# A change to a kernel

A Trainium2 kernel in Tile. Each change is traced through the code before it is run; then its result is given, and at the end why.

## The inputs

From the reference program:

~~~python
D_MODEL = 2048
BATCH = 1
SEQ = 256
DEPTH = 2
N_MIXERS = 2
N_META = 16
FNET_GROUPS = 8
SSD_EXPAND = 2
D_INNER = SSD_EXPAND * D_MODEL
SSD_HEAD_DIM = 64
SSD_HEADS = D_INNER // SSD_HEAD_DIM
SSD_GROUPS = 8
SSD_STATE = 128
CONV_WIDTH = 5
CHUNK = 256
GN = SSD_GROUPS * SSD_STATE
CONV_DIM = D_INNER + 2 * GN
D_IN_PROJ = D_INNER + CONV_DIM + 2 * SSD_HEADS
D_FF = (((8 * D_MODEL + 2) // 3 + 255) // 256) * 256
N_FNET = (DEPTH + 1) // 2
N_SSD = DEPTH // 2
EPS = 1e-6
kernel_name = "hybrid_fnet_ssd_meta_encoder"
_drawn_inputs = setup_inputs
def setup_inputs(seed: int = 0) -> dict:
    key = jax.random.key(seed)
    ks = jax.random.split(key, 18)
    f32 = jnp.float32
    nrm = lambda k, shape, s: jax.random.normal(k, shape, f32) * s
    dt0 = jnp.exp(jax.random.uniform(ks[9], (N_SSD, 2, SSD_HEADS), f32, math.log(1e-3), math.log(1e-1)))
    return {
        "x": nrm(ks[0], (BATCH, SEQ, D_MODEL), 1.0),
        "meta_tokens": nrm(ks[1], (N_META, D_MODEL), 1.0),
        "norm_mix_w": 1.0 + nrm(ks[2], (DEPTH, D_MODEL), 0.02),
        "norm_ffn_w": 1.0 + nrm(ks[3], (DEPTH, D_MODEL), 0.02),
        "norm_final_w": 1.0 + nrm(ks[4], (D_MODEL,), 0.02),
        "fnet_w_out": nrm(ks[5], (N_FNET, D_MODEL, D_MODEL), D_MODEL ** -0.5),
        "ssd_w_in": nrm(ks[6], (N_SSD, D_MODEL, D_IN_PROJ), D_MODEL ** -0.5),
        "ssd_conv_w": nrm(ks[7], (N_SSD, CONV_WIDTH, CONV_DIM), CONV_WIDTH ** -0.5),
        "ssd_conv_b": nrm(ks[8], (N_SSD, CONV_DIM), 0.01),
        "ssd_dt_bias": dt0 + jnp.log(-jnp.expm1(-dt0)),
        "ssd_a_log": jnp.log(jax.random.uniform(ks[10], (N_SSD, 2, SSD_HEADS), f32, 1.0, 16.0)),
        "ssd_d": 1.0 + nrm(ks[11], (N_SSD, SSD_HEADS), 0.02),
        "ssd_norm_w": 1.0 + nrm(ks[12], (N_SSD, D_INNER), 0.02),
        "ssd_w_out": nrm(ks[13], (N_SSD, D_INNER, D_MODEL), D_INNER ** -0.5),
        "ffn_w_gate": nrm(ks[14], (DEPTH, D_MODEL, D_FF), D_MODEL ** -0.5),
        "ffn_w_up": nrm(ks[15], (DEPTH, D_MODEL, D_FF), D_MODEL ** -0.5),
        "ffn_w_down": nrm(ks[16], (DEPTH, D_FF, D_MODEL), D_FF ** -0.5),
    }
def setup_inputs(seed=0):
    import zlib
    import numpy as np
    out = dict(_drawn_inputs(seed))
    spreads = {}
    factors = {'norm_ffn_w': 3.086,
     'norm_final_w': 2.862,
     'ssd_conv_b': 5.805,
     'ssd_d': 8.0,
     'ssd_norm_w': 4.537}
    for name, (base, spread) in spreads.items():
        noise = np.random.default_rng([zlib.crc32(name.encode()), seed]).standard_normal(out[name].shape)
        drawn = base * np.exp(spread * noise) if base else spread * noise
        out[name] = __import__('jax').numpy.asarray(drawn.astype(out[name].dtype))
    for name, factor in factors.items():
        out[name] = (out[name] * factor).astype(out[name].dtype)
    return out
~~~

## The kernel

This version passes the check below.

~~~python
from contextlib import ExitStack
import numpy as np
import concourse.bacc as bacc
import concourse.bass as bass
import concourse.tile as tile
from concourse import mybir
from concourse._compat import with_exitstack
from concourse.bass_utils import run_bass_kernel_spmd
F32 = mybir.dt.float32
F32R = mybir.dt.float32r
I32 = mybir.dt.int32
AF = mybir.ActivationFunctionType
ALU = mybir.AluOpType
PSUM = bass.MemoryType.PSUM
DRAM = bass.MemoryType.DRAM
P = 128
D = 2048
NB = D // P
NM = 16
S = 256
L = NM + S
FG = 8
FD = D // FG
NK = L // 2 + 1
DI = 4096
HD = 64
H = 64
G = 8
HG = H // G
NST = 128
DFF = 5632
NF = DFF // P
EPS = 1e-6
CA = (NM, NM + P)
CB = (NM + P, L)
ZC, XC, BC, CC, TC = 0, DI, 2 * DI, 2 * DI + G * NST, 2 * DI + 2 * G * NST
NRAW, NSP = 3, 4
HC = 8
NEG = -1.0e30
@with_exitstack
def encoder(ctx: ExitStack, tc: tile.TileContext, I, out):
    nc = tc.nc
    V, SC, GP, PE = nc.vector, nc.scalar, nc.gpsimd, nc.tensor
    const = ctx.enter_context(tc.tile_pool(name="const", bufs=1))
    wpool = ctx.enter_context(tc.tile_pool(name="wpool", bufs=1))
    pmm = ctx.enter_context(tc.tile_pool(name="pmm", bufs=4, space=PSUM))
    ptp = ctx.enter_context(tc.tile_pool(name="ptp", bufs=4, space=PSUM))
    dram = ctx.enter_context(tc.tile_pool(name="dram", bufs=1, space=DRAM))
    def mmtile():
        return pmm.tile([P, 512], F32, tag="mm", name="mm")
    def tptile():
        return ptp.tile([P, 512], F32, tag="tp", name="tp")
    hT = const.tile([P, NB, L], F32, name="hT")
    gh = const.tile([P, NB, L], F32R, name="gh")
    gl = const.tile([P, NB, L], F32R, name="gl")
    ident = const.tile([P, P], F32, name="ident")
    ones = const.tile([P, P], F32, name="ones")
    cols = const.tile([P, 4 * P], F32, name="cols")
    rbc = const.tile([P, L], F32, name="rbc")
    ssq = const.tile([P, L], F32, name="ssq")
    def col(i):
        return cols[:, i : i + 1]
    def wmix(i, b):
        return col(i * NB + b)
    def wffn(i, b):
        return col(32 + i * NB + b)
    def weights(src, k0, nk, c0, ncol):
        w = wpool.tile([P, nk, ncol], F32, tag="w", name="w", bufs=NRAW)
        nc.sync.dma_start(
            w, src[k0 * P : (k0 + nk) * P, c0 : c0 + ncol].rearrange("(k p) c -> p k c", p=P)
        )
        parts = []
        n = min(nk, 1024 // ncol)
        for k in range(0, nk, n):
            ks = slice(k, k + n)
            wh = wpool.tile([P, n, ncol], F32R, tag="wh", name="wh", bufs=NSP)
            SC.copy(wh, w[:, ks, :])
            wl = wpool.tile([P, n, ncol], F32R, tag="wl", name="wl", bufs=NSP)
            V.tensor_tensor(out=wl, in0=w[:, ks, :], in1=wh.bitcast(F32), op=ALU.subtract)
            parts.append((wh, wl))
        return parts
    def mm3(ps, lhs, rhs, start, stop):
        PE.matmul(ps, lhs[0], rhs[0], start=start, stop=False)
        PE.matmul(ps, lhs[0], rhs[1], start=False, stop=False)
        PE.matmul(ps, lhs[1], rhs[0], start=False, stop=stop)
    def wsl(u, k, c0=0, n=P):
        each = u[0][0].shape[1]
        return tuple(x[:, k % each, c0 : c0 + n] for x in u[k // each])
    def gsl(k, a, b=L):
        return gh[:, k, a:b], gl[:, k, a:b]
    def gemm_in(src, c0, lo):
        n = L - lo
        pss = [mmtile(), mmtile()]
        for k0 in (0, 8):
            u = weights(src, k0, 8, c0, 256)
            for k in range(8):
                for j in range(2):
                    mm3(pss[j][:, :n], wsl(u, k, j * P), gsl(k0 + k, lo), k0 + k == 0, k0 + k == NB - 1)
        return pss
    def rsqrt(pool, x, shape, tag, eng=V):
        yi = pool.tile(shape, I32, tag=tag + "i", name=tag + "i")
        t = pool.tile(shape, F32, tag=tag + "t", name=tag + "t")
        y = pool.tile(shape, F32, tag=tag + "y", name=tag + "y")
        V.tensor_scalar(out=yi, in0=x.bitcast(I32), scalar1=1, scalar2=None, op0=ALU.logical_shift_right)
        V.tensor_scalar(out=y.bitcast(I32), in0=yi, scalar1=-1.0, scalar2=float(0x5F3759DF),
                        op0=ALU.mult, op1=ALU.add)
        for it in range(3):
            eng.tensor_tensor(out=t, in0=y, in1=y, op=ALU.mult)
            eng.tensor_tensor(out=t, in0=t, in1=x, op=ALU.mult)
            eng.tensor_scalar(out=t, in0=t, scalar1=-0.5, scalar2=1.5, op0=ALU.mult, op1=ALU.add)
            eng.tensor_tensor(out=y, in0=t, in1=y, op=ALU.mult)
        return y
    npool = ctx.enter_context(tc.tile_pool(name="npool", bufs=1))
    def norm_block(b, wcol, lo):
        SC.activation(gh[:, b, lo:], hT[:, b, lo:], AF.Identity, bias=0.0, scale=wcol)
        V.scalar_tensor_tensor(out=gl[:, b, lo:], in0=hT[:, b, lo:], scalar=wcol,
                               in1=gh[:, b, lo:].bitcast(F32), op0=ALU.mult, op1=ALU.subtract)
        if b == 0:
            SC.activation(ssq[:, lo:], hT[:, b, lo:], AF.Square)
        else:
            sq = npool.tile([P, L], F32, tag="sq", name="sq", bufs=1)
            SC.activation(sq[:, lo:], hT[:, b, lo:], AF.Square)
            GP.tensor_tensor(out=ssq[:, lo:], in0=ssq[:, lo:], in1=sq[:, lo:], op=ALU.add)
    def norm_scale(lo):
        ps = tptile()
        PE.matmul(ps[:, : L - lo], ones, ssq[:, lo:], start=True, stop=True)
        x = npool.tile([P, L], F32, tag="nx", name="nx")
        V.tensor_scalar(out=x[:, lo:], in0=ps[:, : L - lo], scalar1=1.0 / D, scalar2=EPS,
                        op0=ALU.mult, op1=ALU.add)
        yi = npool.tile([P, L], I32, tag="nyi", name="nyi")
        t = npool.tile([P, L], F32, tag="nyi", name="nt")
        y = rbc
        V.tensor_scalar(out=yi[:, lo:], in0=x[:, lo:].bitcast(I32), scalar1=1, scalar2=None,
                        op0=ALU.logical_shift_right)
        V.tensor_scalar(out=y[:, lo:].bitcast(I32), in0=yi[:, lo:], scalar1=-1.0, scalar2=float(0x5F3759DF),
                        op0=ALU.mult, op1=ALU.add)
        for it in range(3):
            V.tensor_tensor(out=t[:, lo:], in0=y[:, lo:], in1=y[:, lo:], op=ALU.mult)
            V.scalar_tensor_tensor(out=t[:, lo:], in0=t[:, lo:], scalar=-0.5, in1=x[:, lo:],
                                   op0=ALU.mult, op1=ALU.mult)
            V.scalar_tensor_tensor(out=y[:, lo:], in0=t[:, lo:], scalar=1.5, in1=y[:, lo:],
                                   op0=ALU.add, op1=ALU.mult)
    with ExitStack() as fx:
        early = fx.enter_context(tc.tile_pool(name="early", bufs=1))
        xA = early.tile([P, D], F32, name="xA")
        xB = early.tile([P, D], F32, name="xB")
        xM = early.tile([NM, D], F32, name="xM")
        tok = early.tile([P, 2, 2 * NK], F32, name="tok")
        tokM = early.tile([NM, 2 * NK], F32, name="tokM")
        feat = early.tile([P, 2, 2, FD], F32, name="feat")
        rows = early.tile([P, 4, P], F32, name="rows")
        vT = early.tile([P, NB, 2 * NK], F32, name="vT")
        fh = early.tile([P, NB, L], F32R, name="fh")
        fl = early.tile([P, NB, L], F32R, name="fl")
        xin = I["x"][0]
        nc.sync.dma_start(xM, I["meta_tokens"])
        nc.sync.dma_start(xA, xin[0:P])
        for q in range(2):
            cs = slice(q * 1024, (q + 1) * 1024)
            nc.sync.dma_start(xB[:, cs], xin[P : 2 * P, cs])
        SC.dma_start(ident, I["c_ident"])
        nc.sync.dma_start(tok, I["c_tok"])
        nc.sync.dma_start(tokM, I["c_tokm"])
        nc.sync.dma_start(rows, I["vectors"].rearrange("(i r) p -> r i p", r=P))
        GP.dma_start(feat, I["c_feat"])
        V.memset(ones, 1.0)
        ms3 = early.tile([P, 3], F32, name="ms3")
        V.memset(ms3, 1.0)
        sst = early.tile([P, 2], F32, name="sst")
        junk = vT.rearrange("p b k -> p (b k)")[:, :D]
        SC.activation(junk[:NM], xM, AF.Square, accum_out=sst[:NM, 0:1])
        SC.activation(junk, xA, AF.Square, accum_out=sst[:, 1:2])
        V.tensor_scalar(out=ms3[:NM, 0:1], in0=sst[:NM, 0:1], scalar1=1.0 / D, scalar2=None, op0=ALU.mult)
        V.tensor_scalar(out=ms3[:, 1:2], in0=sst[:, 1:2], scalar1=1.0 / D, scalar2=None, op0=ALU.mult)
        bst = early.tile([P, 4, 6], F32, name="bst")
        for q in range(4):
            V.bn_stats(out=bst[:, q, :], in_=xB[:, q * 512 : (q + 1) * 512])
        mv = early.tile([P, 2], F32, name="mv")
        V.bn_aggr(out=mv, in_=bst)
        V.scalar_tensor_tensor(out=ms3[:, 2:3], in0=mv[:, 0:1], scalar=mv[:, 0:1], in1=mv[:, 1:2],
                               op0=ALU.mult, op1=ALU.add)
        V.tensor_scalar(out=ms3, in0=ms3, scalar1=EPS, scalar2=None, op0=ALU.add)
        r3 = rsqrt(early, ms3, [P, 3], "r3")
        V.tensor_scalar(out=tokM, in0=tokM, scalar1=r3[:NM, 0:1], scalar2=None, op0=ALU.mult)
        V.tensor_scalar(out=tok[:, 0, :], in0=tok[:, 0, :], scalar1=r3[:, 1:2], scalar2=None, op0=ALU.mult)
        V.tensor_scalar(out=tok[:, 1, :], in0=tok[:, 1, :], scalar1=r3[:, 2:3], scalar2=None, op0=ALU.mult)
        for b in range(NB):
            bs = slice(b * P, (b + 1) * P)
            ps = mmtile()
            PE.transpose(ps[:, 0:NM], xM[:, bs], ident[:NM, :NM])
            PE.transpose(ps[:, CA[0] : CA[1]], xA[:, bs], ident)
            PE.transpose(ps[:, CB[0] : CB[1]], xB[:, bs], ident)
            SC.copy(hT[:, b, :], ps[:, :L])
        ps = tptile()
        for i in range(4):
            PE.transpose(ps[:, i * P : (i + 1) * P], rows[:, i, :], ident)
        SC.copy(cols, ps)
        for b in range(NB):
            bs = slice(b * P, (b + 1) * P)
            ps = mmtile()
            PE.matmul(ps[:, : 2 * NK], xM[:, bs], tokM, start=True, stop=False)
            PE.matmul(ps[:, : 2 * NK], xA[:, bs], tok[:, 0, :], start=False, stop=False)
            PE.matmul(ps[:, : 2 * NK], xB[:, bs], tok[:, 1, :], start=False, stop=True)
            if b % 2:
                SC.activation(vT[:, b, :], ps[:, : 2 * NK], AF.Identity, bias=0.0, scale=wmix(0, b))
            else:
                V.tensor_scalar(out=vT[:, b, :], in0=ps[:, : 2 * NK], scalar1=wmix(0, b), scalar2=None,
                                op0=ALU.mult)
        v4 = vT.rearrange("p (u b) k -> p u b k", b=2)
        fh4 = fh.rearrange("p (u b) t -> p u b t", b=2)
        fl4 = fl.rearrange("p (u b) t -> p u b t", b=2)
        for g0, ng in ((0, 3), (3, 3), (6, 2)):
            for j in range(2):
                js = slice(j * P, (j + 1) * P)
                pa, pb = mmtile(), mmtile()
                n = ng * NK
                for kb in range(2):
                    PE.matmul(pa[:, :n], feat[:, 0, kb, js], v4[:, g0 : g0 + ng, kb, 0:NK],
                              start=kb == 0, stop=kb == 1)
                for kb in range(2):
                    PE.matmul(pb[:, :n], feat[:, 1, kb, js], v4[:, g0 : g0 + ng, kb, NK : 2 * NK],
                              start=kb == 0, stop=kb == 1)
                sb = early.tile([P, 3, NK], F32, tag="sb", name="sb", bufs=1)
                SC.copy(sb[:, :ng, :], pb[:, :n].rearrange("p (u k) -> p u k", k=NK))
                pav = pa[:, :n].rearrange("p (u k) -> p u k", k=NK)
                f = early.tile([P, 3, L], F32, tag="f", name="f", bufs=1)
                V.tensor_tensor(out=f[:, :ng, 0:NK], in0=pav, in1=sb[:, :ng, :], op=ALU.subtract)
                V.tensor_tensor(out=f[:, :ng, L - 1 : NK - 1 : -1], in0=pav[:, :, 1 : NK - 1],
                                in1=sb[:, :ng, 1 : NK - 1], op=ALU.add)
                SC.copy(fh4[:, g0 : g0 + ng, j, :], f[:, :ng, :])
                V.tensor_tensor(out=fl4[:, g0 : g0 + ng, j, :], in0=f[:, :ng, :],
                                 in1=fh4[:, g0 : g0 + ng, j, :].bitcast(F32), op=ALU.subtract)
        for mp in range(NB // 2):
            pss = [mmtile(), mmtile()]
            for k0 in (0, 8):
                u = weights(I["fnet_w_out"][0], k0, 8, mp * 256, 256)
                for k in range(8):
                    for j in range(2):
                        mm3(pss[j][:, :L], wsl(u, k, j * P), (fh[:, k0 + k, :], fl[:, k0 + k, :]),
                            k0 + k == 0, k0 + k == NB - 1)
            for j in range(2):
                m = 2 * mp + j
                V.tensor_tensor(out=hT[:, m, :], in0=pss[j][:, :L], in1=hT[:, m, :], op=ALU.add)
                norm_block(m, wffn(0, m), 0)
        norm_scale(0)
    def swiglu(layer, lo, tmp, pieces, down):
        n = L - lo
        wg, wu = I["ffn_w_gate"][layer], I["ffn_w_up"][layer]
        pending, f0 = None, 0
        for nf in pieces:
            hh = tmp.tile([P, HC, n], F32R, tag="hh", name="hh", bufs=2)
            hl = tmp.tile([P, HC, n], F32R, tag="hl", name="hl", bufs=2)
            for fp in range(nf // 2):
                c0 = (f0 + 2 * fp) * P
                s2 = []
                for ps in gemm_in(wg, c0, lo):
                    t1 = tmp.tile([P, n], F32, tag="t1", name="t1", bufs=2)
                    V.tensor_tensor(out=t1, in0=ps[:, :n], in1=rbc[:, lo:], op=ALU.mult)
                    s1 = tmp.tile([P, n], F32, tag="s1", name="s1", bufs=3)
                    SC.activation(s1, t1, AF.Silu)
                    GP.tensor_tensor(out=s1, in0=s1, in1=rbc[:, lo:], op=ALU.mult)
                    s2.append(s1)
                for j, ps in enumerate(gemm_in(wu, c0, lo)):
                    f = 2 * fp + j
                    t2 = tmp.tile([P, n], F32, tag="t2", name="t2", bufs=2)
                    V.tensor_tensor(out=t2, in0=ps[:, :n], in1=s2[j], op=ALU.mult)
                    SC.copy(hh[:, f, :], t2)
                    GP.tensor_tensor(out=hl[:, f, :], in0=t2, in1=hh[:, f, :].bitcast(F32), op=ALU.subtract)
            if pending is not None:
                down(*pending)
            pending = (f0, nf, hh, hl)
            f0 += nf
        down(*pending)
    with ExitStack() as fx:
        tmp = fx.enter_context(tc.tile_pool(name="ffn0", bufs=1))
        def down0(f0, nf, hh, hl):
            for mp in range(NB // 2):
                pss = [mmtile(), mmtile()]
                u = weights(I["ffn_w_down"][0], f0, nf, mp * 256, 256)
                for k in range(nf):
                    for j in range(2):
                        mm3(pss[j][:, :L], wsl(u, k, j * P), (hh[:, k, :], hl[:, k, :]), k == 0, k == nf - 1)
                for j in range(2):
                    m = 2 * mp + j
                    V.tensor_tensor(out=hT[:, m, :], in0=pss[j][:, :L], in1=hT[:, m, :], op=ALU.add)
                    if f0 + nf == NF:
                        norm_block(m, wmix(1, m), 0)
        swiglu(0, 0, tmp, (4, 8, 8, 8, 8, 8), down0)
        norm_scale(0)
    with ExitStack() as fx:
        sc0 = fx.enter_context(tc.tile_pool(name="ssdc", bufs=1))
        w_in = I["ssd_w_in"][0]
        w_out = I["ssd_w_out"][0]
        tm = sc0.tile([P, 5, P], F32, name="tm")
        tmM = sc0.tile([NM, 2, HD], F32, name="tmM")
        dsk = sc0.tile([P, H], F32, name="dsk")
        rtok = sc0.tile([P, 2], F32, name="rtok")
        scr = dram.tile([P, 2 * P], F32, name="scr")
        GP.dma_start(dsk, I["ssd_d"][0].partition_broadcast(P))
        sp = fx.enter_context(tc.tile_pool(name="ssd", bufs=1))
        def heads(ap, n=P):
            return ap.unsqueeze(2).broadcast_to([n, HG, HD])
        def byhead(ap):
            return ap.rearrange("p (e d) -> p e d", d=HD)
        def pbtile():
            return sp.tile([P, HG * P], F32, tag="pb", name="pb", bufs=4)
        sched = {}
        clock = [0]
        def later(n, fn):
            sched.setdefault(clock[0] + n, []).append(fn)
        def slot_done():
            for fn in sched.pop(clock[0], []):
                fn()
            clock[0] += 1
        def step_sizes():
            u = weights(w_in, 0, NB, TC, P)
            ps = mmtile()
            for k in range(NB):
                mm3(ps[:, :L], wsl(u, k), gsl(k, 0), k == 0, k == NB - 1)
            pr = tptile()
            PE.matmul(pr[:, 0:1], ssq[:, CA[0] : CA[1]], ones[:, 0:1], start=True, stop=True)
            PE.matmul(pr[:, 1:2], ssq[:, CB[0] : CB[1]], ones[:, 0:1], start=True, stop=True)
            mst = sc0.tile([P, 2], F32, name="mst")
            V.tensor_scalar(out=mst, in0=pr[:, 0:2], scalar1=1.0 / D, scalar2=EPS, op0=ALU.mult, op1=ALU.add)
            rt = rsqrt(sc0, mst, [P, 2], "rt", GP)
            V.tensor_copy(rtok, rt)
            room = [pbtile()[:, : 3 * L].rearrange("p (i t) -> p i t", t=L) for i in range(4)]
            v, t, q, y, dt, dA, ld, incl, pq, q1, t2, t3 = [room[i // 3][:, i % 3, :] for i in range(12)]
            V.tensor_tensor(out=v, in0=ps[:, :L], in1=rbc, op=ALU.mult)
            V.tensor_scalar(out=v, in0=v, scalar1=col(64), scalar2=None, op0=ALU.add)
            acol = sc0.tile([P, 1], F32, name="acol")
            SC.activation(acol, col(65), AF.Exp)
            V.scalar_tensor_tensor(out=t, in0=v, scalar=-1.0, in1=v, op0=ALU.mult, op1=ALU.max)
            SC.activation(t, t, AF.Exp, scale=-1.0)
            V.tensor_scalar(out=q, in0=t, scalar1=2.0, scalar2=None, op0=ALU.add)
            V.reciprocal(q, q)
            V.tensor_tensor(out=t, in0=t, in1=q, op=ALU.mult)
            V.tensor_tensor(out=q, in0=t, in1=t, op=ALU.mult)
            V.tensor_scalar(out=y, in0=q, scalar1=1.0 / 15.0, scalar2=None, op0=ALU.mult)
            for c in (13, 11, 9, 7, 5, 3):
                V.scalar_tensor_tensor(out=y, in0=y, scalar=1.0 / c, in1=q, op0=ALU.add, op1=ALU.mult)
            V.scalar_tensor_tensor(out=y, in0=y, scalar=1.0, in1=t, op0=ALU.add, op1=ALU.mult)
            V.tensor_scalar(out=v, in0=v, scalar1=0.0, scalar2=None, op0=ALU.max)
            V.scalar_tensor_tensor(out=dt, in0=y, scalar=2.0, in1=v, op0=ALU.mult, op1=ALU.add)
            V.tensor_scalar(out=dA, in0=dt, scalar1=acol, scalar2=-1.0, op0=ALU.mult, op1=ALU.mult)
            V.tensor_scalar(out=dt, in0=dt, scalar1=1.0e-37, scalar2=None, op0=ALU.max)
            SC.activation(ld, dt, AF.Ln)
            for a, b in ((0, NM), CA, CB):
                V.tensor_tensor_scan(out=incl[:, a:b], data0=ones[:, : b - a], data1=dA[:, a:b], initial=0.0,
                                     op0=ALU.mult, op1=ALU.add)
            V.tensor_copy(pq[0:H, :], incl[0:H, :])
            V.memset(pq[H:, :], 0.0)
            for a, b in (CA, CB):
                V.tensor_copy(pq[H:, a + 1 : b], incl[H:, a : b - 1])
            GP.dma_start(scr, pq[:, NM:])
            totM, totA = incl[:, NM - 1 : NM], incl[:, CA[1] - 1 : CA[1]]
            totMA = sc0.tile([P, 1], F32, name="totMA")
            V.tensor_tensor(out=totMA, in0=totM, in1=totA, op=ALU.add)
            V.tensor_tensor(out=q1[0:H], in0=ld[0:H], in1=pq[0:H], op=ALU.subtract)
            V.tensor_tensor(out=q1[H:], in0=ld[H:], in1=pq[H:], op=ALU.add)
            a0, a1 = CA
            b0, b1 = CB
            SC.activation(t2[0:H, 0:NM], q1[0:H, 0:NM], AF.Exp, bias=totM[0:H])
            SC.activation(t2[0:H, a0:a1], q1[0:H, a0:a1], AF.Exp, bias=totA[0:H])
            SC.activation(t2[H:, a0:a1], pq[H:, a0:a1], AF.Exp, bias=totA[H:], scale=-1.0)
            SC.activation(t2[0:H, b0:b1], pq[0:H, b0:b1], AF.Exp)
            SC.activation(t2[H:, b0:b1], q1[H:, b0:b1], AF.Exp)
            SC.activation(t3[0:H, 0:NM], q1[0:H, 0:NM], AF.Exp, bias=totMA[0:H])
            SC.activation(t3[0:H, a0:a1], pq[0:H, a0:a1], AF.Exp)
            def to_tok():
                ps = tptile()
                PE.transpose(ps[:, 0:P], q1[:, a0:a1], ident)
                PE.transpose(ps[:, P : 2 * P], q1[:, b0:b1], ident)
                V.tensor_copy(tm[:, 0:2, :], ps[:, : 2 * P].rearrange("p (c h) -> p c h", h=P))
                ps = tptile()
                PE.transpose(ps[:, 0:P], t2[:, a0:a1], ident)
                PE.transpose(ps[:, P : 2 * P], t2[:, b0:b1], ident)
                PE.transpose(ps[:, 2 * P : 2 * P + H], t3[0:H, a0:a1], ident[:H, :H])
                V.tensor_copy(tm[:, 2:4, :], ps[:, : 2 * P].rearrange("p (c h) -> p c h", h=P))
                V.tensor_copy(tm[:, 4, 0:H], ps[:, 2 * P : 2 * P + H])
                ps = tptile()
                PE.transpose(ps[:NM, 0:H], t2[0:H, 0:NM], ident[:H, :H])
                PE.transpose(ps[:NM, H : 2 * H], t3[0:H, 0:NM], ident[:H, :H])
                V.tensor_copy(tmM, ps[:NM, : 2 * H].rearrange("p (c h) -> p c h", h=H))
            later(2, to_tok)
        def conv(ps, blk, lo, dst):
            n = L - lo
            u = sp.tile([P, L], F32, tag="cu", name="cu", bufs=2)
            V.tensor_tensor(out=u[:, :n], in0=ps[:, :n], in1=rbc[:, lo:], op=ALU.mult)
            a = sp.tile([P, L], F32, tag="ca", name="ca", bufs=2)
            def w(j):
                return col(114 + j * 48 + blk)
            SC.activation(a[:, :n], u[:, :n], AF.Identity, bias=col(66 + blk), scale=w(2))
            for j, (o0, o1, i0) in ((0, (2, n, 0)), (1, (1, n, 0)), (3, (0, n - 1, 1)), (4, (0, n - 2, 2))):
                V.scalar_tensor_tensor(out=a[:, o0:o1], in0=u[:, i0 : i0 + o1 - o0], scalar=w(j),
                                       in1=a[:, o0:o1], op0=ALU.mult, op1=ALU.add)
            SC.activation(dst, a[:, :n], AF.Silu)
        def to_tokens(src, dst, dstM):
            ps = tptile()
            PE.transpose(ps[:, 0:P], src[:, CA[0] : CA[1]], ident)
            PE.transpose(ps[:, P : 2 * P], src[:, CB[0] : CB[1]], ident)
            PE.transpose(ps[:NM, 2 * P : 3 * P], src[:, 0:NM], ident)
            SC.copy(dst, ps[:, : 2 * P].rearrange("p (c d) -> p c d", d=P))
            SC.copy(dstM, ps[:NM, 2 * P : 3 * P])
        def out_group(gi, q, yh, yl):
            u = weights(w_out, gi * 4, 4, q * 512, 512)
            for jp in range(2):
                pss = [mmtile(), mmtile()]
                for k in range(4):
                    for j in range(2):
                        mm3(pss[j][:, :S], wsl(u, k, (2 * jp + j) * P), (yh[:, k, :], yl[:, k, :]), k == 0, k == 3)
                for j, ps in enumerate(pss):
                    m = 4 * q + 2 * jp + j
                    V.tensor_tensor(out=hT[:, m, NM:], in0=ps[:, :S], in1=hT[:, m, NM:], op=ALU.add)
                    if gi == G - 1:
                        norm_block(m, wffn(1, m), NM)
        def group_rest(gi, cT, btok, btokM, xt, xtM, zs, cb):
            gj = gi % 2
            fo, bo = gi * HG, H + gi * HG
            bt, btM, ct = btok[:, gj], btokM[:, gj, :], cT[:, gj, 2:]
            kern = {}
            def kernels(c):
                for d in range(2):
                    pb = pbs[gi, c, d]
                    o, sgn = ((fo, 1.0), (bo, -1.0))[d]
                    for e in range(HG):
                        SC.activation(pb[:, e, :], pb[:, e, :], AF.Exp, bias=tm[:, c, o + e : o + e + 1], scale=sgn)
                k = pbs[gi, c, 0]
                V.tensor_tensor(out=k, in0=k, in1=pbs[gi, c, 1], op=ALU.add)
                V.tensor_tensor(out=k, in0=k, in1=cb[:, c, :].unsqueeze(1).broadcast_to([P, HG, P]),
                                op=ALU.mult)
                kern[c] = k
            xw = sp.tile([P, 2, 512], F32, tag="xw", name="xw", bufs=1)
            xwM = sp.tile([NM, 512], F32, tag="xwM", name="xwM", bufs=1)
            st = sp.tile([P, 3, 512], F32, tag="st", name="st", bufs=1)
            def weigh():
                GP.tensor_tensor(out=byhead(xw[:, 0, :]), in0=byhead(xt[:, 0, :]),
                                 in1=heads(tm[:, 2, fo : fo + HG]), op=ALU.mult)
                GP.tensor_tensor(out=byhead(xw[:, 1, :]), in0=byhead(xt[:, 1, :]),
                                 in1=heads(tm[:, 3, bo : bo + HG]), op=ALU.mult)
                for i, dst in enumerate((xwM, xtM)):
                    GP.tensor_tensor(out=byhead(dst), in0=byhead(xtM),
                                     in1=heads(tmM[:, i, fo : fo + HG], NM), op=ALU.mult)
            def states():
                ps = tptile()
                PE.matmul(ps, btM, xwM, start=True, stop=True)
                SC.copy(st[:, 0, :], ps)
                ps = tptile()
                PE.matmul(ps, bt[:, 0, :], xw[:, 0, :], start=True, stop=False)
                PE.matmul(ps, btM, xtM, start=False, stop=True)
                SC.copy(st[:, 1, :], ps)
                ps = tptile()
                PE.matmul(ps, bt[:, 1, :], xw[:, 1, :], start=True, stop=True)
                SC.copy(st[:, 2, :], ps)
            sums = sp.tile([P, 2], F32, tag="sums", name="sums", bufs=2)
            yg = sp.tile([P, 2, 512], F32, tag="yg", name="yg", bufs=1)
            def mix(c):
                cs = slice(c * P, (c + 1) * P)
                yc = yg[:, c, :]
                po = tptile()
                PE.matmul(po, ct[:, cs], st[:, c, :], start=True, stop=True)
                V.tensor_tensor(out=byhead(yc), in0=byhead(po),
                                in1=heads(tm[:, 4 if c == 0 else 3, fo : fo + HG]), op=ALU.mult)
                xd = sp.tile([P, 512], F32, tag="xd", name="xd", bufs=1)
                GP.tensor_tensor(out=byhead(xd), in0=byhead(xt[:, c, :]),
                                 in1=heads(dsk[:, fo : fo + HG]), op=ALU.mult)
                if c == 0:
                    po = tptile()
                    PE.matmul(po, ct[:, cs], st[:, 2, :], start=True, stop=True)
                    yb = sp.tile([P, 512], F32, tag="yb", name="yb", bufs=1)
                    V.tensor_tensor(out=byhead(yb), in0=byhead(po),
                                    in1=heads(tm[:, 2, bo : bo + HG]), op=ALU.mult)
                    GP.tensor_tensor(out=xd, in0=xd, in1=yb, op=ALU.add)
                V.tensor_tensor(out=yc, in0=yc, in1=xd, op=ALU.add)
                py = tptile()
                for e in range(HG):
                    PE.matmul(py[:, e * HD : (e + 1) * HD], kern[c][:, e, :],
                              xt[:, c, e * HD : (e + 1) * HD], start=True, stop=True)
                V.tensor_tensor(out=yc, in0=py, in1=yc, op=ALU.add)
                V.tensor_tensor(out=yc, in0=yc, in1=zs[:, c, :], op=ALU.mult)
                sqj = sp.tile([P, 512], F32, tag="yb", name="sqj", bufs=1)
                SC.activation(sqj, yc, AF.Square, accum_out=sums[:, c : c + 1])
            yh = sp.tile([P, 4, S], F32R, tag="yh", name="yh", bufs=2)
            yl = sp.tile([P, 4, S], F32R, tag="yl", name="yl", bufs=2)
            def norm():
                V.tensor_scalar(out=sums, in0=sums, scalar1=1.0 / 512, scalar2=EPS, op0=ALU.mult, op1=ALU.add)
                rg = rsqrt(sp, sums, [P, 2], "rg", GP)
                later(1, lambda: back(rg))
            def back(rg):
                for c in range(2):
                    dg = sp.tile([P, P], F32, tag="dg", name="dg", bufs=1)
                    V.tensor_scalar(out=dg, in0=ident, scalar1=rg[:, c : c + 1], scalar2=None, op0=ALU.mult)
                    ps = tptile()
                    for j in range(4):
                        PE.matmul(ps[:, j * P : (j + 1) * P], yg[:, c, j * P : (j + 1) * P], dg,
                                  start=True, stop=True)
                    for j in range(4):
                        pj, wj = ps[:, j * P : (j + 1) * P], col(354 + 4 * gi + j)
                        yhj = yh[:, j, c * P : (c + 1) * P]
                        SC.activation(yhj, pj, AF.Identity, bias=0.0, scale=wj)
                        V.scalar_tensor_tensor(out=yl[:, j, c * P : (c + 1) * P], in0=pj, scalar=wj,
                                               in1=yhj.bitcast(F32), op0=ALU.mult, op1=ALU.subtract)
            drop(gi)
            weigh()
            kernels(0)
            later(1, states)
            later(1, lambda: kernels(1))
            later(2, lambda: mix(0))
            later(3, lambda: mix(1))
            if gi + 1 < G:
                later(3, lambda: decays(gi + 1))
            later(4, norm)
            return yh, yl
        def decays(gi):
            for c in range(2):
                for d in range(2):
                    pb = pbtile().rearrange("p (e l) -> p e l", l=P)
                    GP.dma_start(pb, scr[d * H + gi * HG : d * H + (gi + 1) * HG, c * P : (c + 1) * P]
                                 .partition_broadcast(P))
                    pbs[gi, c, d] = pb
        def drop(gi):
            for c in range(2):
                for d in range(2):
                    pb = pbs[gi, c, d]
                    sgn = 1 if d == 0 else -1
                    GP.affine_select(out=pb, in_=pb, pattern=[[0, HG], [sgn, P]], compare_op=ALU.is_ge,
                                     fill=sgn * NEG, base=0, channel_multiplier=-sgn)
        step_sizes()
        slot_done()
        outs, pbs = {}, {}
        later(2, lambda: decays(0))
        for gi in range(G):
            if gi % 2 == 0:
                bT = sp.tile([P, 2, L], F32, tag="bT", name="bT", bufs=2)
                cT = sp.tile([P, 2, S + 2], F32, tag="cT", name="cT", bufs=1)
                btok = sp.tile([P, 2, 2, P], F32, tag="btok", name="btok", bufs=2)
                btokM = sp.tile([NM, 2, P], F32, tag="btokM", name="btokM", bufs=2)
                for j, ps in enumerate(gemm_in(w_in, BC + gi * P, 0)):
                    conv(ps, 32 + gi + j, 0, bT[:, j, :])
                    later(1, lambda j=j, bT=bT, btok=btok, btokM=btokM:
                          to_tokens(bT[:, j, :], btok[:, j], btokM[:, j, :]))
                slot_done()
                for j, ps in enumerate(gemm_in(w_in, CC + gi * P, NM - 2)):
                    conv(ps, 40 + gi + j, NM - 2, cT[:, j, :])
                slot_done()
            xt = sp.tile([P, 2, 512], F32, tag="xt", name="xt", bufs=2)
            xtM = sp.tile([NM, 512], F32, tag="xtM", name="xtM", bufs=1)
            cb = sp.tile([P, 2, P], F32, tag="cb", name="cb", bufs=1)
            def source_target(gj=gi % 2, cb=cb, bT=bT, cT=cT):
                ps = tptile()
                for c, (a, b) in enumerate((CA, CB)):
                    PE.matmul(ps[:, c * P : (c + 1) * P], bT[:, gj, a:b], cT[:, gj, 2 + c * P : 2 + (c + 1) * P],
                              start=True, stop=True)
                SC.copy(cb, ps[:, : 2 * P].rearrange("p (c l) -> p c l", l=P))
            later(1, source_target)
            for h2 in range(2):
                for j, ps in enumerate(gemm_in(w_in, XC + gi * 512 + h2 * 256, 0)):
                    bj = 2 * h2 + j
                    xs = sp.tile([P, L], F32, tag="xs", name="xs", bufs=4)
                    conv(ps, 4 * gi + bj, 0, xs)
                    later(1, lambda xs=xs, xt=xt, xtM=xtM, bj=bj:
                          to_tokens(xs, xt[:, :, bj * P : (bj + 1) * P], xtM[:, bj * P : (bj + 1) * P]))
                slot_done()
            zs = sp.tile([P, 2, 512], F32, tag="zs", name="zs", bufs=1)
            pz = [mmtile(), mmtile()]
            for k in range(NB):
                if k % 4 == 0:
                    u = weights(w_in, k, 4, ZC + gi * 512, 512)
                for c, (a, b) in enumerate((CA, CB)):
                    mm3(pz[c], gsl(k, a, b), wsl(u, k % 4, 0, 512), k == 0, k == NB - 1)
            for c in range(2):
                SC.activation(zs[:, c, :], pz[c], AF.Silu, scale=rtok[:, c : c + 1])
            rest = (gi, cT, btok, btokM, xt, xtM, zs, cb)
            later(0, lambda rest=rest: outs.__setitem__(rest[0], group_rest(*rest)))
            slot_done()
            for go in (gi - 2, gi - 1) if gi == G - 1 else (gi - 2,):
                if go >= 0:
                    for h2 in range(2):
                        for q in (2 * h2, 2 * h2 + 1):
                            out_group(go, q, *outs[go])
                            if go == G - 2 and h2 == 1:
                                slot_done()
                        if not (go == G - 2 and h2 == 1):
                            slot_done()
        while sched:
            slot_done()
        for q in range(4):
            out_group(G - 1, q, *outs[G - 1])
        norm_scale(NM)
    with ExitStack() as fx:
        tmp = fx.enter_context(tc.tile_pool(name="ffn1", bufs=1))
        htok = tmp.tile([P, 2, D], F32, name="htok")
        fw = tmp.tile([P, D], F32, name="fw")
        GP.dma_start(fw, I["norm_final_w"].partition_broadcast(P))
        sums = tmp.tile([P, 2, 4], F32, name="fsums")
        sqj = tmp.tile([P, 512], F32, name="fsq")
        ms = tmp.tile([P, 2], F32, name="fms")
        def down1(f0, nf, hh, hl):
            if f0 == 0:
                for q in range(4):
                    for c, (a, b) in enumerate((CA, CB)):
                        ps = tptile()
                        for j in range(4):
                            PE.transpose(ps[:, j * P : (j + 1) * P], hT[:, 4 * q + j, a:b], ident)
                        SC.copy(htok[:, c, q * 512 : (q + 1) * 512], ps)
            last = f0 + nf == NF
            def add(c, q, pd):
                hc = htok[:, c, q * 512 : (q + 1) * 512]
                V.tensor_tensor(out=hc, in0=pd, in1=hc, op=ALU.add)
                if last:
                    SC.activation(sqj, hc, AF.Square, accum_out=sums[:, c, q : q + 1])
                    if (c, q) != (1, 3):
                        GP.tensor_tensor(out=hc, in0=hc, in1=fw[:, q * 512 : (q + 1) * 512], op=ALU.mult)
            def product(c, q, us, pd, ks):
                ts = slice(c * P, (c + 1) * P)
                for k in ks:
                    mm3(pd, (hh[:, k, ts], hl[:, k, ts]), wsl(us[k // 4], k % 4, 0, 512), k == 0, k == nf - 1)
            def units(q):
                return [weights(I["ffn_w_down"][1], f0 + k0, min(4, nf), q * 512, 512) for k0 in range(0, nf, 4)]
            if not last:
                for q in range(4):
                    us = units(q)
                    pds = [mmtile(), mmtile()]
                    for k in range(nf):
                        for c in range(2):
                            product(c, q, us, pds[c], (k,))
                    for c in range(2):
                        add(c, q, pds[c])
                return
            us = [units(q) for q in range(4)]
            for c in range(2):
                for q in range(4):
                    pd = mmtile()
                    product(c, q, us[q], pd, range(nf))
                    add(c, q, pd)
                final_norm(c)
        def final_norm(c):
            mc = ms[:, c : c + 1]
            V.tensor_reduce(out=mc, in_=sums[:, c, :], op=ALU.add, axis=mybir.AxisListType.X)
            V.tensor_scalar(out=mc, in0=mc, scalar1=1.0 / D, scalar2=EPS, op0=ALU.mult, op1=ALU.add)
            rf = rsqrt(tmp, mc, [P, 1], f"rf{c}", V if c else GP)
            for q in (3, 1, 0, 2):
                qs = slice(q * 512, (q + 1) * 512)
                hc = htok[:, c, qs]
                if (c, q) == (1, 3):
                    V.scalar_tensor_tensor(out=hc, in0=hc, scalar=rf, in1=fw[:, qs], op0=ALU.mult, op1=ALU.mult)
                elif c == 0 or q in (1, 2):
                    SC.activation(hc, hc, AF.Identity, bias=0.0, scale=rf)
                else:
                    V.tensor_scalar(out=hc, in0=hc, scalar1=rf, scalar2=None, op0=ALU.mult)
                nc.sync.dma_start(out[0, c * P : (c + 1) * P, qs], hc)
        swiglu(1, NM, tmp, (8, 8, 8, 8, 8, 2, 2), down1)
def tables():
    t = np.arange(L)[:, None]
    k = np.arange(NK)[None, :]
    th = 2 * np.pi * ((t * k) % L) / L
    s = 1.0 / np.sqrt(L * FD)
    tk = np.concatenate([np.cos(th), np.sin(th)], 1) * s
    tok = tk[NM:].reshape(2, P, 2 * NK).transpose(1, 0, 2)
    d = np.arange(FD)
    ph = 2 * np.pi * ((d[:, None] * d[None, :]) % FD) / FD
    feat = np.stack([np.cos(ph), np.sin(ph)], 0).reshape(2, 2, P, FD).transpose(2, 0, 1, 3)
    c = {"c_ident": np.eye(P), "c_tok": tok, "c_tokm": tk[:NM], "c_feat": feat}
    return {n: np.ascontiguousarray(a, dtype=np.float32) for n, a in c.items()}
_BIG = ["x", "meta_tokens", "norm_final_w", "fnet_w_out", "ssd_w_in", "ssd_d", "ssd_w_out", "ffn_w_gate", "ffn_w_up",
        "ffn_w_down"]
_VECTORS = ["norm_mix_w", "norm_ffn_w", "ssd_dt_bias", "ssd_a_log", "ssd_conv_b", "ssd_conv_w", "ssd_norm_w"]
def arrays_of(inputs):
    a = {n: np.ascontiguousarray(inputs[n]) for n in _BIG}
    v = np.concatenate([np.asarray(inputs[n]).reshape(-1, P) for n in _VECTORS], 0)
    a["vectors"] = np.concatenate([v, np.zeros((4 * P - v.shape[0], P), v.dtype)], 0)
    a.update(tables())
    return a
def kernel(**inputs):
    arrays = arrays_of(inputs)
    nc = bacc.Bacc("TRN2", target_bir_lowering=False, num_devices=1)
    I = {n: nc.dram_tensor(n, a.shape, mybir.dt.from_np(a.dtype), kind="ExternalInput").ap()
         for n, a in arrays.items()}
    out = nc.dram_tensor("out", (1, S, D), F32, kind="ExternalOutput").ap()
    with tile.TileContext(nc) as tc:
        encoder(tc, I, out)
    r = run_bass_kernel_spmd(nc, [arrays], core_ids=[0])
    return r.results[0]["out"]
~~~

## The check

Each version is built for the chip and then run in the instruction-level simulator with its race detector on. The run must end, and the outputs must be finite and agree with the reference within bounds. A version can fail by a data race, a semaphore race, a deadlock, NaN or inf, wrong values, a read of memory that it has not written, or a refusal by the build. The simulator fills memory that was never written with NaN and refuses most reads of bytes that still belong to an earlier tile. Tile gives a tile its slot at its first write; tiles of one tag take their slots in the order in which the code first writes them, while other ready work may be reordered; a deadlock over slots is found when the kernel is built. The race detector takes semaphore waits and drains, with what follows from them, as order. Queue order serves between TensorE's matmuls and transposes, except in the row-tile case below; on another engine it does not order a compute instruction's write after an earlier compute instruction's read, whatever the distance. It also counts as data races, when nothing orders them, two engines on one PSUM bank and 32-partition quadrant, reads included; two matmuls from different row tiles of one tiling mode into one bank and quadrant; and two Pool instructions in which different Q7 cores both read or both write the same 16 partitions, the cores being counted from each operand's start partition. A wait on an engine's compute instruction covers its earlier compute instructions. Most reads of SBUF or PSUM bytes last written under another tensor's name are refused, padding included.

## Change 1, to the kernel above

~~~diff
--- before.py
+++ after.py
@@ -484,8 +484,8 @@
             yl = sp.tile([P, 4, S], F32R, tag="yl", name="yl", bufs=2)
             def norm():
                 V.tensor_scalar(out=sums, in0=sums, scalar1=1.0 / 512, scalar2=EPS, op0=ALU.mult, op1=ALU.add)
-                rg = rsqrt(sp, sums, [P, 2], "rg", GP)
-                later(1, lambda: back(rg))
+                rg = rsqrt(sp, sums, [P, 2], "rg")
+                later(2 if gi + 1 < G else 1, lambda: back(rg))
             def back(rg):
                 for c in range(2):
                     dg = sp.tile([P, P], F32, tag="dg", name="dg", bufs=1)
~~~

### Trace

1. The diff has one hunk, in `norm()`.
 - `rg = rsqrt(sp, sums, [P, 2], "rg")` moves the three Newton rounds from GpSimd to the default `eng=V`. It touches `sums` and tags `rgi`, `rgt`, `rgy` (one buffer each), all in SBUF.
 - `later(2 if gi + 1 < G else 1, lambda: back(rg))` moves `back` one slot later for groups 0 to 6. `back` reads `yg`, writes `dg`, tag `tp` PSUM tiles, and `yh`/`yl`.

2. Are the VectorE operands legal? `t`, `y` and `x` are [128, 2] F32 in SBUF, all from partition 0. `tensor_tensor` and `tensor_scalar` are legal there. `y` is first written by V through `y.bitcast(I32)`, and `t` by the first product. The arithmetic keeps the same formula, and Tile supplies the semaphores. This closes.

3. Slot numbers. `step_sizes()` is followed by the slot at clock 0. For gi=0: B is clock 1, C is 2, the two X halves are 3 and 4, and `group_rest(0)` runs at T0=5. For gi=1 there are no B/C slots: X is 6 and 7, T1=8, and `go=-1` adds none. For gi=2: B 9, C 10, X 11 and 12, T2=13, then two out slots 14 and 15. T3=18, T4=25, T5=30, T6=37, T7=42.

4. `norm` is at T+4 and `back` is now at T+6. `mix(0)` of the next group is at T_next+2. A middle trip: `back(2)` at 19, `mix(0)` of group 3 at 20. Group 6: `back(6)` at 43, `mix(0)` of group 7 at 44. Group 1: `back(1)` at 14, `mix(0)` of group 2 at 15. All are in order. Group 7 keeps `later(1)`: norm at 46, back at 47, which is the last slot of the loop, before `out_group(G - 1, ...)`.

5. Is `outs[0]` used before `back(0)` is emitted? `out_group(0, ...)` comes after slot 13, and `back(0)` is at slot 11. `out_group(6)` starts after slot 44, and `back(6)` is at 43. No consumer precedes its producer.

6. Group 0 to group 1 is the short gap, T1-T0=3. `mix(0)` of group 1 lands at clock 10 and `mix(1)` at clock 11, both appended at clock 8. `norm(0)` runs at clock 9 and appends `back(0)` to clock 11. So the list at 11 begins `mix(1)` of group 1, `decays(2)`, `back(0)`. Before the change, `back(0)` was at clock 10, after `mix(0)` of group 1 but before `mix(1)`.

7. Does that matter for `yg`? It is `tag="yg", bufs=1`. The first write of group 1's `yg` is in `mix(0)`: `V.tensor_tensor(out=byhead(yc), in0=byhead(po), ...)`. It needs group 0's `yg` released, and `back(0)` reads that tile: `PE.matmul(ps[...], yg[:, c, ...], dg, ...)`. So this V write can be issued only after `back(0)`'s matmuls. Other ready work may pass it, so this alone is no cycle. The question becomes what `back(0)` needs.

8. `back(0)` needs `ps = tptile()`, of tag `tp` with 4 buffers, given in code order of first writes. The `tp` tiles from clock 10 on are:
 - `mix(0)`: first `po`, read only by the blocked `yg` write. Held, 1.
 - `mix(0)`: second `po`, read into `yb`. The earlier `yb`-tag tile is `sqj` of group 0, finished without `back`. Released.
 - `mix(0)`: `py`, read by `out=yc, in0=py, in1=yc`, which writes the new `yg`. Held, 2.
 - Clock 10 `to_tokens` twice: copied by ScalarE into `btok`/`btokM`, which have two buffers. Released.
 - `mix(1)`: `po`, read by the write of `yg[:, 1, :]`, the same new tile. Held, 3.
 - `mix(1)`: `py`, read into `yc`. Held, 4.
 - `back(0)`, c=0: `ps`. This is a fifth tile, and no slot is free.

9. Could the scheduler give `back(0)`'s `ps` a slot ahead of `mix(1)`'s `po` or `py`? They share tag `tp`, whose tiles are first written in code order, so no. Could a held tile be freed otherwise? Each one's only reader writes group 1's `yg`, which has one slot, still owned by group 0 until `back(0)` reads it. The cycle is: `yg`(1) write, `back(0)` matmul, `ps` slot, release of `po`/`py`, `yg`(1) write.

10. Comparison with the old placement as a count: at clock 10 only 2 `tp` tiles were held when `back(0)` asked for one, leaving 2 free. The added slot brings in exactly the two tiles that fill the tag.

11. Weighing: the engine move is harmless. The later `back(0)` closes a slot cycle over `tp` (4) and `yg` (1) that no order of ready work can open. The forecast is that the build finds a deadlock in scheduling groups 0 and 1, ahead of any simulated value.

Verdict before the run: it deadlocks (chance of passing: 4 in 100).

### Result

The version deadlocked.

~~~text
DeadlockException: Deadlock detected!
Tile xd_11899 (needed by I-11900, InstTensorTensor from kernel.py::465) is waiting for a slot of tag 'xd' (without tag= or offset=, a tile's tag is its name) of pool 'ssd' (bufs=1); all of that tag's slots are held by xd_11722.
Tile dg_11938 (needed by I-11939, InstTensorScalarPtr from kernel.py::492) is waiting for a slot of tag 'dg' (without tag= or offset=, a tile's tag is its name) of pool 'ssd' (bufs=1); all of that tag's slots are held by dg_11923.
Tile yg_11360 (needed by I-11721, InstTensorTensor from kernel.py::462) is waiting for a slot of tag 'yg' (without tag= or offset=, a tile's tag is its name) of pool 'ssd' (bufs=1); all of that tag's slots are held by yg_10792.
Tile tp_11925 (needed by I-11926, InstMatmult from kernel.py::495) is waiting for a slot of tag 'tp' (without tag= or offset=, a tile's tag is its name) of pool 'ptp' (bufs=4); all of that tag's slots are held by tp_11719, tp_11730, tp_11896, tp_11902.
Tile pb_12831 (needed by I-12832, InstDMACopy from kernel.py::518) is waiting for a slot of tag 'pb' (without tag= or offset=, a tile's tag is its name) of pool 'ssd' (bufs=4); all of that tag's slots are held by pb_11915, pb_11919, pb_12825, pb_12829.
Tile zs_12125 (needed by I-12264, InstActivation from kernel.py::572) is waiting for a slot of tag 'zs' (without tag= or offset=, a tile's tag is its name) of pool 'ssd' (bufs=1); all of that tag's slots are held by zs_11176.
Tile wh_12511 (needed by I-12512, InstTensorCopy from kernel.py::77) is waiting for a slot of tag 'wh' (without tag= or offset=, a tile's tag is its name) of pool 'wpool' (bufs=4); all of that tag's slots are held by wh_12321, wh_12325, wh_12387, wh_12391.
Tile w_12728 (needed by I-12729, InstDMACopy from kernel.py::69) is waiting for a slot of tag 'w' (without tag= or offset=, a tile's tag is its name) of pool 'wpool' (bufs=3); all of that tag's slots are held by w_12509, w_12575, w_12670.
[cut]
~~~

## Trying a fix

Steps 6 to 10 found this. Tile yg_11360 waits for yg_10792, whose reader in `back(0)` waits for tp_11925 while tp_11719, tp_11730, tp_11896 and tp_11902 hold tag `tp`. Only group 0 has a successor three slots later, so only its delay must go.

~~~diff
--- before.py
+++ after.py
@@ -486,5 +486,5 @@
                 V.tensor_scalar(out=sums, in0=sums, scalar1=1.0 / 512, scalar2=EPS, op0=ALU.mult, op1=ALU.add)
                 rg = rsqrt(sp, sums, [P, 2], "rg")
-                later(2 if gi + 1 < G else 1, lambda: back(rg))
+                later(2 if 0 < gi < G - 1 else 1, lambda: back(rg))
             def back(rg):
                 for c in range(2):
~~~

`back(0)` returns to clock 10, before `mix(1)` of group 1, with two `tp` tiles held and two free. Groups 1 to 6 are followed at least five slots later, so `back` at T+6 precedes the next `mix(0)` at T+7 or later. `yh`/`yl` have their old tiles read by T+2. The remaining risk is a fault in the delayed groups or the VectorE rounds that the deadlock hid; the counts show none. Chance of passing: 90 in 100.

The patched version passed the check.

The run confirms that the build finds a slot for every tile and that simulated values agree; the patched version was not run on a chip. The patch cures the fault: `back` of group 0 is again written before `mix(1)` of group 1. It gives up the extra slot for group 0 alone, while groups 1 to 6 keep it. VectorE rounds and delay were only run together, so the run proves neither alone.

## Why change 1 failed

The rule that decides the case is stated with the check: tiles of one tag are first written in the order in which the code writes them, and a tile takes its slot at its first write. So the `ps` of a `back` written later cannot go ahead of `po` and `py` tiles written earlier, however ready its matmuls are. Before the change, `later(1, lambda: back(rg))` protected these lines: it placed group 0's `back` at clock 10, where `ptp` with `bufs=4` still had two slots free.

On a chip. The build stops while the instructions are being ordered, so no program exists and nothing reaches a chip.

The trace in hindsight. Step 8 decided it, and its count of held `tp` tiles holds; step 9 rightly rules out that `ps` could overtake. The recounted clocks of `group_rest` agree with step 3: 5, 8, 13, 18, 25, 30, 37 and 42. Step 4 samples groups 1, 2 and 6; over groups 1 to 6 the closest pairs of `back` and the next `mix(0)` are 14 against 15, 19 against 20, 31 against 32 and 43 against 44. The patched version keeps the VectorE `rsqrt` and passes, which bears out step 2.

To carry over. When a deferred reader of a `bufs=1` tile is moved later, work out the clock of each group, the shortest gap between groups above all, and count, for each tag of PSUM or SBUF in which the moved reader's work needs a slot, the tiles first written before it whose own readers must write the next tile of the `bufs=1` tag. If they fill that tag and the moved reader needs one more, the slots form a cycle.
